# Shorter score lookahead and a re-phased softmax pipeline across the engines in the windowed attention stage

A Trainium2 kernel in raw Bass, reviewed for correctness before it was run.

## The reference

~~~python
import jax, jax.numpy as jnp
from jax import lax
import numpy as np
D_MODEL = 1024
BATCH = 1
SEQ = 1024
DEPTH = 2
GRID_W = 64
CTX_LEN = 256
EPS = 1e-6
NEG_INF = -1e30
LRU_WIDTH = D_MODEL
LRU_HEADS = 16
LRU_BLOCK = LRU_WIDTH // LRU_HEADS
LRU_C = 8.0
CONV_W = 4
CONV_LEFT = 2
FNET_WIDTH = D_MODEL
FNET_GROUPS = 8
FNET_GROUP_DIM = FNET_WIDTH // FNET_GROUPS
L0_IN_WIDTH = 2 * LRU_WIDTH + 2 * FNET_WIDTH
L0_MIX_WIDTH = LRU_WIDTH + FNET_WIDTH
HEAD_DIM = 64
N_Q_HEADS = D_MODEL // HEAD_DIM
N_KV_HEADS = 4
GQA_GROUP = N_Q_HEADS // N_KV_HEADS
Q_WIDTH = N_Q_HEADS * HEAD_DIM
KV_WIDTH = N_KV_HEADS * HEAD_DIM
L1_IN_WIDTH = 2 * Q_WIDTH + 2 * KV_WIDTH
WINDOW = 128
BLOCK = 128
ROPE_BASE = 10000.0
kernel_name = "hybrid_rglru_fourier_window_gqa_ctx_prefix"
def rms_norm(x, g):
    xf = x.astype(jnp.float32)
    y = xf * lax.rsqrt(jnp.mean(xf * xf, axis=-1, keepdims=True) + EPS)
    return (y * g.astype(jnp.float32)).astype(x.dtype)
def modulation(cvec, w_mod, b_mod):
    m = jax.nn.silu(cvec) @ w_mod + b_mod
    return jnp.split(m, 3, axis=-1)
def centred_depthwise_conv(u, w, b):
    n = u.shape[1]
    up = jnp.pad(u, ((0, 0), (CONV_LEFT, CONV_W - 1 - CONV_LEFT), (0, 0)))
    out = b + up[:, 0:n] * w[0]
    for k in range(1, CONV_W):
        out = out + up[:, k:k + n] * w[k]
    return out
def block_diag_linear(u, w, b):
    bsz, n, _ = u.shape
    y = jnp.einsum('bnhd,hde->bnhe', u.reshape(bsz, n, LRU_HEADS, LRU_BLOCK), w)
    return y.reshape(bsz, n, LRU_WIDTH) + b
def rglru_coeffs(u, w_a, b_a, w_x, b_x, lam):
    uf = u.astype(jnp.float32)
    r = jax.nn.sigmoid(block_diag_linear(uf, w_a.astype(jnp.float32), b_a.astype(jnp.float32)))
    i = jax.nn.sigmoid(block_diag_linear(uf, w_x.astype(jnp.float32), b_x.astype(jnp.float32)))
    log_a = -LRU_C * r * jax.nn.softplus(-lam.astype(jnp.float32))
    a = jnp.exp(log_a)
    bterm = jnp.sqrt(-jnp.expm1(2.0 * log_a)) * (i * uf)
    return a, bterm
def linear_scan(a, b, h0):
    b = b.at[:, 0].add(a[:, 0] * h0)
    def combine(lft, rgt):
        return (lft[0] * rgt[0], rgt[0] * lft[1] + rgt[1])
    _, h = lax.associative_scan(combine, (a, b), axis=1)
    return h
def rglru_bidirectional(u_lat, u_ctx, w_a, b_a, w_x, b_x, lam):
    y_lat = None
    y_ctx = None
    for d in range(2):
        ul = u_lat if d == 0 else jnp.flip(u_lat, axis=1)
        uc = u_ctx if d == 0 else jnp.flip(u_ctx, axis=1)
        a_c, b_c = rglru_coeffs(uc, w_a[d], b_a[d], w_x[d], b_x[d], lam[d])
        h_c = linear_scan(a_c, b_c, jnp.zeros_like(b_c[:, 0]))
        a_l, b_l = rglru_coeffs(ul, w_a[d], b_a[d], w_x[d], b_x[d], lam[d])
        h_l = linear_scan(a_l, b_l, h_c[:, -1])
        if d == 1:
            h_c = jnp.flip(h_c, axis=1)
            h_l = jnp.flip(h_l, axis=1)
        y_lat = h_l if y_lat is None else y_lat + h_l
        y_ctx = h_c if y_ctx is None else y_ctx + h_c
    return y_lat, y_ctx
def fourier_mix(u, w_f, b_f):
    bsz, n, _ = u.shape
    ug = u.astype(jnp.float32).reshape(bsz, n, FNET_GROUPS, FNET_GROUP_DIM)
    f = jnp.fft.fft2(ug, axes=(1, 3), norm="ortho").real
    y = jnp.einsum('bngd,gde->bnge', f, w_f.astype(jnp.float32)).reshape(bsz, n, FNET_WIDTH)
    return (y + b_f.astype(jnp.float32)).astype(u.dtype)
def lru_fourier_layer(h_lat, h_ctx, w_in, w_conv, b_conv, w_a, b_a, w_x, b_x, lam,
                      w_f, b_f, w_out, with_ctx_out):
    o1, o2, o3 = LRU_WIDTH, 2 * LRU_WIDTH, 2 * LRU_WIDTH + FNET_WIDTH
    z = h_lat @ w_in
    u_l, g_l, f_l, gf_l = z[..., :o1], z[..., o1:o2], z[..., o2:o3], z[..., o3:]
    if with_ctx_out:
        zc = h_ctx @ w_in
        u_c, g_c, f_c, gf_c = zc[..., :o1], zc[..., o1:o2], zc[..., o2:o3], zc[..., o3:]
    else:
        u_c = h_ctx @ w_in[:, :o1]
    u_l = centred_depthwise_conv(u_l, w_conv, b_conv)
    u_c = centred_depthwise_conv(u_c, w_conv, b_conv)
    r_l, r_c = rglru_bidirectional(u_l, u_c, w_a, b_a, w_x, b_x, lam)
    mix_l = jnp.concatenate([r_l * jax.nn.silu(g_l), fourier_mix(f_l, w_f, b_f) * jax.nn.silu(gf_l)], axis=-1)
    y_lat = mix_l @ w_out
    y_ctx = None
    if with_ctx_out:
        mix_c = jnp.concatenate([r_c * jax.nn.silu(g_c), fourier_mix(f_c, w_f, b_f) * jax.nn.silu(gf_c)], axis=-1)
        y_ctx = mix_c @ w_out
    return y_lat, y_ctx
def axial_rope_tables(n):
    t = jnp.arange(n)
    row = (t // GRID_W).astype(jnp.float32)
    col = (t % GRID_W).astype(jnp.float32)
    half = HEAD_DIM // 2
    freqs = ROPE_BASE ** (-jnp.arange(0, half, 2, dtype=jnp.float32) / half)
    ar = row[:, None] * freqs[None, :]
    ac = col[:, None] * freqs[None, :]
    return jnp.cos(ar), jnp.sin(ar), jnp.cos(ac), jnp.sin(ac)
def rope_1d(x, cos, sin):
    x1, x2 = jnp.split(x, 2, axis=-1)
    cos = cos[None, :, None, :].astype(x.dtype)
    sin = sin[None, :, None, :].astype(x.dtype)
    return jnp.concatenate([x1 * cos - x2 * sin, x2 * cos + x1 * sin], axis=-1)
def axial_rope(x, cos_r, sin_r, cos_c, sin_c):
    half = HEAD_DIM // 2
    return jnp.concatenate([rope_1d(x[..., :half], cos_r, sin_r),
                            rope_1d(x[..., half:], cos_c, sin_c)], axis=-1)
def window_gqa_layer(h_lat, h_ctx, w_in, sink, w_out, with_ctx_out):
    bsz, n, _ = h_lat.shape
    n_ctx = h_ctx.shape[1]
    nb = n // BLOCK
    scale = HEAD_DIM ** -0.5
    o1, o2, o3 = Q_WIDTH, Q_WIDTH + KV_WIDTH, Q_WIDTH + 2 * KV_WIDTH
    z = h_lat @ w_in
    q = z[..., :o1].reshape(bsz, n, N_Q_HEADS, HEAD_DIM)
    k = z[..., o1:o2].reshape(bsz, n, N_KV_HEADS, HEAD_DIM)
    v = z[..., o2:o3].reshape(bsz, n, N_KV_HEADS, HEAD_DIM)
    g = z[..., o3:]
    cos_r, sin_r, cos_c, sin_c = axial_rope_tables(n)
    q = axial_rope(q, cos_r, sin_r, cos_c, sin_c)
    k = axial_rope(k, cos_r, sin_r, cos_c, sin_c)
    zc = h_ctx @ w_in[:, o1:o3]
    k_c = zc[..., :KV_WIDTH].reshape(bsz, n_ctx, N_KV_HEADS, HEAD_DIM)
    v_c = zc[..., KV_WIDTH:].reshape(bsz, n_ctx, N_KV_HEADS, HEAD_DIM)
    sink_f = sink.astype(jnp.float32).reshape(1, 1, N_KV_HEADS, GQA_GROUP, 1, 1)
    qb = q.reshape(bsz, nb, BLOCK, N_KV_HEADS, GQA_GROUP, HEAD_DIM)
    pad = ((0, 0), (BLOCK, BLOCK), (0, 0), (0, 0))
    kp = jnp.pad(k, pad).reshape(bsz, nb + 2, BLOCK, N_KV_HEADS, HEAD_DIM)
    vp = jnp.pad(v, pad).reshape(bsz, nb + 2, BLOCK, N_KV_HEADS, HEAD_DIM)
    kw = jnp.concatenate([kp[:, :-2], kp[:, 1:-1], kp[:, 2:]], axis=2)
    vw = jnp.concatenate([vp[:, :-2], vp[:, 1:-1], vp[:, 2:]], axis=2)
    s_lat = jnp.einsum('bnqkgd,bnskd->bnkgqs', qb, kw).astype(jnp.float32) * scale
    blk = jnp.arange(nb)[:, None, None]
    qpos = blk * BLOCK + jnp.arange(BLOCK)[None, :, None]
    kpos = (blk - 1) * BLOCK + jnp.arange(3 * BLOCK)[None, None, :]
    valid = (jnp.abs(qpos - kpos) <= WINDOW) & (kpos >= 0) & (kpos < n)
    s_lat = jnp.where(valid[None, :, None, None], s_lat, NEG_INF)
    s_ctx = jnp.einsum('bnqkgd,bskd->bnkgqs', qb, k_c).astype(jnp.float32) * scale
    s_sink = jnp.broadcast_to(sink_f, s_lat.shape[:-1] + (1,))
    probs = jax.nn.softmax(jnp.concatenate([s_lat, s_ctx, s_sink], axis=-1), axis=-1)
    p_lat = probs[..., :3 * BLOCK].astype(v.dtype)
    p_ctx = probs[..., 3 * BLOCK:3 * BLOCK + n_ctx].astype(v.dtype)
    o = (jnp.einsum('bnkgqs,bnskd->bnqkgd', p_lat, vw)
         + jnp.einsum('bnkgqs,bskd->bnqkgd', p_ctx, v_c)).reshape(bsz, n, Q_WIDTH)
    y_lat = (o * jax.nn.silu(g)) @ w_out
    y_ctx = None
    if with_ctx_out:
        q_c = (h_ctx @ w_in[:, :o1]).reshape(bsz, n_ctx, N_KV_HEADS, GQA_GROUP, HEAD_DIM)
        g_c = h_ctx @ w_in[:, o3:]
        s_c = jnp.einsum('bqkgd,bskd->bkgqs', q_c, k_c).astype(jnp.float32) * scale
        s_cs = jnp.broadcast_to(sink_f[0], s_c.shape[:-1] + (1,))
        pr = jax.nn.softmax(jnp.concatenate([s_c, s_cs], axis=-1), axis=-1)[..., :n_ctx]
        o_c = jnp.einsum('bkgqs,bskd->bqkgd', pr.astype(v_c.dtype), v_c).reshape(bsz, n_ctx, Q_WIDTH)
        y_ctx = (o_c * jax.nn.silu(g_c)) @ w_out
    return y_lat, y_ctx
def setup_inputs(seed: int = 0) -> dict:
    key = jax.random.key(seed)
    ks = jax.random.split(key, 32)
    f32 = jnp.float32
    d = D_MODEL
    def nrm(k, shape, s):
        return jax.random.normal(k, shape, f32) * s
    a0 = jax.random.uniform(ks[13], (2, LRU_WIDTH), f32, 0.9, 0.999)
    return {
        "x": nrm(ks[0], (BATCH, SEQ, d), 1.0),
        "c": nrm(ks[1], (BATCH, d), 1.0),
        "ctx": nrm(ks[2], (BATCH, CTX_LEN, d), 1.0),
        "c_ctx": nrm(ks[3], (d,), 1.0),
        "l0_w_mod": nrm(ks[4], (d, 3 * d), 0.5 * d ** -0.5),
        "l0_b_mod": nrm(ks[5], (3 * d,), 0.01),
        "l0_g_pre": 1.0 + nrm(ks[6], (d,), 0.05),
        "l0_g_post": 1.0 + nrm(ks[7], (d,), 0.05),
        "l0_w_in": nrm(ks[8], (d, L0_IN_WIDTH), d ** -0.5),
        "l0_w_conv": nrm(ks[9], (CONV_W, LRU_WIDTH), CONV_W ** -0.5),
        "l0_b_conv": nrm(ks[10], (LRU_WIDTH,), 0.01),
        "l0_w_a": nrm(ks[11], (2, LRU_HEADS, LRU_BLOCK, LRU_BLOCK), LRU_BLOCK ** -0.5),
        "l0_b_a": nrm(ks[12], (2, LRU_WIDTH), 0.01),
        "l0_w_x": nrm(ks[14], (2, LRU_HEADS, LRU_BLOCK, LRU_BLOCK), LRU_BLOCK ** -0.5),
        "l0_b_x": nrm(ks[15], (2, LRU_WIDTH), 0.01),
        "l0_lam": jnp.log(a0) - jnp.log1p(-a0),
        "l0_w_f": nrm(ks[16], (FNET_GROUPS, FNET_GROUP_DIM, FNET_GROUP_DIM), FNET_GROUP_DIM ** -0.5),
        "l0_b_f": nrm(ks[17], (FNET_WIDTH,), 0.01),
        "l0_w_out": nrm(ks[18], (L0_MIX_WIDTH, d), L0_MIX_WIDTH ** -0.5),
        "l1_w_mod": nrm(ks[19], (d, 3 * d), 0.5 * d ** -0.5),
        "l1_b_mod": nrm(ks[20], (3 * d,), 0.01),
        "l1_g_pre": 1.0 + nrm(ks[21], (d,), 0.05),
        "l1_g_post": 1.0 + nrm(ks[22], (d,), 0.05),
        "l1_w_in": nrm(ks[23], (d, L1_IN_WIDTH), d ** -0.5),
        "l1_sink": nrm(ks[24], (N_Q_HEADS,), 1.0),
        "l1_w_out": nrm(ks[25], (Q_WIDTH, d), Q_WIDTH ** -0.5),
    }
def reference(x, c, ctx, c_ctx,
              l0_w_mod, l0_b_mod, l0_g_pre, l0_g_post, l0_w_in, l0_w_conv, l0_b_conv,
              l0_w_a, l0_b_a, l0_w_x, l0_b_x, l0_lam, l0_w_f, l0_b_f, l0_w_out,
              l1_w_mod, l1_b_mod, l1_g_pre, l1_g_post, l1_w_in, l1_sink, l1_w_out):
    layers = (
        dict(w_mod=l0_w_mod, b_mod=l0_b_mod, g_pre=l0_g_pre, g_post=l0_g_post),
        dict(w_mod=l1_w_mod, b_mod=l1_b_mod, g_pre=l1_g_pre, g_post=l1_g_post),
    )
    for layer in range(DEPTH):
        p = layers[layer]
        with_ctx_out = layer < DEPTH - 1
        sh_l, sc_l, gt_l = modulation(c, p["w_mod"], p["b_mod"])
        sh_c, sc_c, gt_c = modulation(c_ctx, p["w_mod"], p["b_mod"])
        h_lat = rms_norm(x, p["g_pre"]) * (1.0 + sc_l[:, None, :]) + sh_l[:, None, :]
        h_ctx = rms_norm(ctx, p["g_pre"]) * (1.0 + sc_c) + sh_c
        if layer % 2 == 0:
            y_lat, y_ctx = lru_fourier_layer(h_lat, h_ctx, l0_w_in, l0_w_conv, l0_b_conv,
                                             l0_w_a, l0_b_a, l0_w_x, l0_b_x, l0_lam,
                                             l0_w_f, l0_b_f, l0_w_out, with_ctx_out)
        else:
            y_lat, y_ctx = window_gqa_layer(h_lat, h_ctx, l1_w_in, l1_sink, l1_w_out, with_ctx_out)
        x = x + gt_l[:, None, :] * rms_norm(y_lat, p["g_post"])
        if with_ctx_out:
            ctx = ctx + gt_c * rms_norm(y_ctx, p["g_post"])
    return x
_drawn_inputs = setup_inputs
def setup_inputs(seed=0):
    import zlib
    import numpy as np
    out = dict(_drawn_inputs(seed))
    spreads = {}
    factors = {'l0_b_mod': 4.203,
     'l0_g_pre': 3.086,
     'l0_g_post': 3.997,
     'l0_b_conv': 7.328,
     'l0_b_a': 8.0,
     'l0_b_x': 8.0,
     'l0_b_f': 8.0,
     'l1_b_mod': 3.67,
     'l1_g_pre': 2.893,
     'l1_g_post': 3.944,
     'l1_sink': 64.0}
    for name, (base, spread) in spreads.items():
        noise = np.random.default_rng([zlib.crc32(name.encode()), seed]).standard_normal(out[name].shape)
        drawn = base * np.exp(spread * noise) if base else spread * noise
        out[name] = __import__('jax').numpy.asarray(drawn.astype(out[name].dtype))
    for name, factor in factors.items():
        out[name] = (out[name] * factor).astype(out[name].dtype)
    return out
~~~

## The kernel before

This version passed the check below.

Parts that the change does not touch are left out, as marked.

~~~python
import numpy as np
from contextlib import ExitStack
import concourse.bass as bass
from concourse import mybir
F32 = mybir.dt.float32
F32R = mybir.dt.float32r
ALU = mybir.AluOpType
ACT = mybir.ActivationFunctionType
AX = mybir.AxisListType
P = 128
D = 1024
KT = D // P
N_LAT, N_CTX = 1024, 256
T = N_LAT + N_CTX
TT = T // P
LT = N_LAT // P
EPS = 1e-6
CHUNKS = [(0, 512), (512, 512), (1024, 256)]
GRID_W = 64
HEAD = 64
N_HEADS, N_KV = 16, 4
ROPE_BASE = 10000.0
NEG_INF = -1e30
SCALE = HEAD ** -0.5
CONV_W, CONV_LEFT = 4, 2
CTX_AT = N_LAT + CONV_LEFT
CONV_N = CTX_AT + N_CTX
RAD = N_LAT // P
N_R = RAD // 2 + 1
TAB_AT = {0: 0, 4: 256, 1: 512, 2: 896, 3: 1280, "c0": 1664, "c1": 1920}
TAB_N = 2176
PQ_N = (N_R + 2) * 256
UV_N = (N_R + 2) * P
MOD_C = 192
ROWS = 5 * D
C_CONV, C_BCONV, C_BA, C_BX, C_LAM, C_BF, N_COLS = 0, 4, 5, 7, 9, 11, 12
# ... lines 37 to 39 left out
def with_semaphores(nc, a, stages):
    used = []
    def sem(name):
        used.append(nc.alloc_semaphore(name=name))
# ... lines 44 to 48 left out
def layer0(nc, a):
    ctx = ExitStack()
    with ctx:
        def sb(name, shape, dt=F32):
            return ctx.enter_context(nc.sbuf_tensor(name, shape, dt))
# ... lines 54 to 59 left out
def setup(nc, a, h_hi, h_lo, cols, silu_c):
    ctx = ExitStack()
    with ctx:
        def sb(name, shape, dt=F32):
            return ctx.enter_context(nc.sbuf_tensor(name, shape, dt))
# ... lines 65 to 79 left out
        pm = ctx.enter_context(nc.psum_tensor("pm", [2, 3 * D], F32))
        pt = ctx.enter_context(nc.psum_tensor("pt", [P, 2, 4, P], F32))
# ... lines 82 to 236 left out
def mixers(nc, a, h_hi, h_lo, cols, silu_c):
    ctx = ExitStack()
    with ctx:
        def sb(name, shape, dt=F32):
            return ctx.enter_context(nc.sbuf_tensor(name, shape, dt))
# ... lines 242 to 253 left out
        A, B, C = sb("A", [P, T]), sb("B", [P, T]), sb("C", [P, T])
        E = sb("E", [P, CONV_N])
        H = sb("H", [P, T])
# ... lines 257 to 265 left out
        slab = ctx.enter_context(nc.psum_tensor("slab", [P, 3, 512], F32))
        W = ctx.enter_context(nc.psum_tensor("W", [P, 4, 512], F32))
        W4 = ctx.enter_context(nc.psum_tensor("W4", [P, 512], F32))
# ... lines 269 to 291 left out
        SLAB_U, SLAB_F, SLAB_GF, SLAB_G = range(4)
# ... lines 293 to 703 left out
def out_projection0(nc, a, gs1):
    ctx = ExitStack()
    with ctx:
        def sb(name, shape, dt=F32):
            return ctx.enter_context(nc.sbuf_tensor(name, shape, dt))
# ... lines 709 to 724 left out
        Y = ctx.enter_context(nc.psum_tensor("Y", [P, 2, D], F32))
        TP = ctx.enter_context(nc.psum_tensor("TP", [P, 2, D], F32))
# ... lines 727 to 946 left out
def projections1(nc, a, kd_hi, kd_lo, vs):
    ctx = ExitStack()
    with ctx:
        def sb(name, shape, dt=F32):
            return ctx.enter_context(nc.sbuf_tensor(name, shape, dt))
# ... lines 952 to 957 left out
        R = sb("rope_in", [P, T])
        Z = sb("rope_swap", [P, N_LAT])
        C = sb("rope_cosined", [P, N_LAT])
        H, L = sb("rot_hi", [P, T], F32R), sb("rot_lo", [P, T], F32R)
        G = sb("gate1", [P, N_LAT])
        ident = sb("ident3", [P, P])
        slab = ctx.enter_context(nc.psum_tensor("slab1", [P, 6, 512], F32))
        VP = ctx.enter_context(nc.psum_tensor("VP", [P, 2, 512], F32))
# ... lines 966 to 976 left out
        V_GROUPS = [(0, 4), (4, 4), (8, 2)]
# ... lines 978 to 1027 left out
            sp.wait_ge(qst, 32 * KT)
            sp.wait_ge(gst, 16 * KT)
        @blk.scalar
        def _(act):
            def split(j, use):
                act.wait_ge(w_ld[j], 16 * use + 16)
                nc.scalar.activation(w_hi[:, j].rearrange("p k n -> p (k n)"), wraw[:, j, :], ACT.Copy).then_inc(wh[j], 1)
            split(0, 0)
            for i in range(TT):
                act.wait_ge(h_ld[i % 2], 16 * (i // 2 + 1))
                nc.scalar.activation(h_hi[:, :, i * P:(i + 1) * P], hraw[:, i % 2], ACT.Copy).then_inc(hh, 1)
                if i == 3:
                    split(1, 0)
            for s in range(4):
                if s in (1, 2):
                    act.wait_ge(rl, s)
                elif s == 3:
                    act.wait_ge(vtr, 3)
                for c, (at, n) in enumerate(CHUNKS):
                    act.wait_ge(kv, 3 * s + c + 1)
                    nc.scalar.activation(R[:, at:at + n], slab[:, 3 * (s % 2) + c, 0:n], ACT.Copy).then_inc(kvr, 1)
                split(s % 2, s // 2 + 1)
                if s < 2:
                    act.wait_ge(ro, s + 1)
                    if s == 1:
                        act.wait_ge(kst, 128)
                    nc.scalar.activation(H[:], R[:], ACT.Copy).then_inc(rh, 1)
                else:
                    for g, (t0, n) in enumerate(V_GROUPS):
                        act.wait_ge(vtr, 3 * (s - 2) + g + 1)
                        nc.scalar.activation(v_part(s - 2, t0, n, 0), v_psum(s - 2, g, n), ACT.Copy).then_inc(vh, 1)
            def body(t, first, last):
                if first:
                    act.wait_ge(vtr, 6)
                else:
                    act.wait_ge(rl, t + 2)
                for c in range(2):
                    act.wait_ge(qd, 2 * t + c + 1)
                    nc.scalar.activation(R[:, 512 * c:512 * c + 512], slab[:, c, :], ACT.Copy).then_inc(qr, 1)
                if not last:
                    split(0, t + 3)
                if not first:
                    act.wait_ge(gst, 16 * t)
                for c in range(2):
                    act.wait_ge(gd, 2 * t + c + 1)
                    nc.scalar.activation(G[:, 512 * c:512 * c + 512], slab[:, 3 + c, :], ACT.Tanh, scale=0.5)\
                        .then_inc(gt, 1)
                if not last:
                    split(1, t + 3)
                act.wait_ge(ro, t + 3)
                if first:
                    act.wait_ge(kst, 256)
                else:
                    act.wait_ge(qst, 32 * t)
                nc.scalar.activation(H[:, 0:N_LAT], R[:, 0:N_LAT], ACT.Copy).then_inc(rh, 1)
            loops(act, body)
        @blk.vector
        def _(dve):
            tt = nc.vector.tensor_tensor
            for i in range(1, TT, 2):
                dve.wait_ge(hh, i + 1)
                tt(h_lo[:, :, i * P:(i + 1) * P], hraw[:, 1], v32(h_hi[:, :, i * P:(i + 1) * P]), ALU.subtract)\
                    .then_inc(hl[1], 1)
            dve.wait_ge(par, 48)
            def rotate(ready, value, n):
                dve.wait_ge(ready, value)
                if not (isinstance(n, int) and n == 0):
                    dve.wait_ge(ro, n)
                tt(C[:], R[:, 0:N_LAT], cos[:], ALU.mult).then_inc(rc, 1)
                nc.vector.stream_shuffle(Z[:], R[:, 0:N_LAT], [(i + 16) % 32 for i in range(32)]).then_inc(sw, 1)
                dve.wait_ge(rc, n + 1)
                dve.wait_ge(sw, n + 1)
                dve.wait_ge(rs, n + 1)
                tt(R[:, 0:N_LAT], C[:], Z[:], ALU.add).then_inc(ro, 1)
            rotate(kvr, 3, 0)
            rotate(kvr, 6, 1)
            for s in range(2):
                for g, (t0, n) in enumerate(V_GROUPS):
                    dve.wait_ge(vh, 3 * s + g + 1)
                    tt(v_part(s, t0, n, 1), v_psum(s, g, n), v32(v_part(s, t0, n, 0)), ALU.subtract).then_inc(vl, 1)
            def body(t, first, last):
                rotate(qr, 2 * t + 2, t + 2)
                for c in range(2):
                    dve.wait_ge(gt, 2 * t + c + 1)
                    nc.vector.scalar_tensor_tensor(out=G[:, 512 * c:512 * c + 512], in0=G[:, 512 * c:512 * c + 512],
                                                   scalar=1.0, in1=slab[:, 3 + c, :], op0=ALU.add,
                                                   op1=ALU.mult).then_inc(gg, 1)
            loops(dve, body)
        @blk.gpsimd
        def _(pool):
            tt = nc.gpsimd.tensor_tensor
            def split(j, use):
                pool.wait_ge(wh[j], use + 1)
                tt(w_lo[:, j].rearrange("p k n -> p (k n)"), wraw[:, j, :],
                   v32(w_hi[:, j].rearrange("p k n -> p (k n)")), ALU.subtract).then_inc(wl[j], 1)
            def sines(n):
                pool.wait_ge(sw, n + 1)
                tt(Z[:], Z[:], sin[:], ALU.mult).then_inc(rs, 1)
            split(0, 0)
            for i in range(0, TT, 2):
                pool.wait_ge(hh, i + 1)
                tt(h_lo[:, :, i * P:(i + 1) * P], hraw[:, 0], v32(h_hi[:, :, i * P:(i + 1) * P]), ALU.subtract)\
                    .then_inc(hl[0], 1)
                if i == 4:
                    split(1, 0)
            pool.wait_ge(par, 48)
            for s in range(2):
                split(s, 1)
                sines(s)
                pool.wait_ge(rh, s + 1)
                tt(L[:], R[:], v32(H[:]), ALU.subtract).then_inc(rl, 1)
            split(0, 2)
            split(1, 2)
            def body(t, first, last):
                if not last:
                    split(0, t + 3)
                sines(t + 2)
                if not last:
                    split(1, t + 3)
                pool.wait_ge(rh, t + 3)
                tt(L[:, 0:N_LAT], R[:, 0:N_LAT], v32(H[:, 0:N_LAT]), ALU.subtract).then_inc(rl, 1)
            loops(pool, body)
        @blk.tensor
        def _(pe):
            def product(j, use, c, at, n):
                out = slab[:, 3 * j + c, 0:n]
                for k in range(KT):
                    rhs_hi, rhs_lo = h_hi[:, k, at:at + n], h_lo[:, k, at:at + n]
                    nc.tensor.matmul(out, w_hi[:, j, k, :], rhs_hi, start=(k == 0), stop=False)
                    nc.tensor.matmul(out, w_hi[:, j, k, :], rhs_lo, start=False, stop=False)
                    last = nc.tensor.matmul(out, w_lo[:, j, k, :], rhs_hi, start=False, stop=(k == KT - 1))
                return last
            def transposes(s):
                pe.wait_ge(kvr, 3 * (s + 2) + 3)
                for g, (t0, n) in enumerate(V_GROUPS):
                    if 3 * s + g >= 2:
                        pe.wait_ge(vl, 3 * s + g - 1)
                    for i in range(n):
                        last = nc.tensor.transpose(VP[:, (3 * s + g) % 2, i * P:(i + 1) * P], R[:, (t0 + i) * P:(t0 + i + 1) * P],
                                                   ident[:])
                    last.then_inc(vtr, 1)
            for s in range(4):
                pe.wait_ge(wl[s % 2], s // 2 + 1)
                for c, (at, n) in enumerate(CHUNKS):
                    if s == 0:
                        tiles = (at + n) // P
                        pe.wait_ge(hl[0], (tiles + 1) // 2)
                        pe.wait_ge(hl[1], tiles // 2)
                    if s >= 2:
                        pe.wait_ge(kvr, 3 * (s - 2) + c + 1)
                    product(s % 2, s // 2, c, at, n).then_inc(kv, 1)
                if s == 3:
                    pe.wait_ge(par, 48)
                    transposes(0)
            def body(t, first, last):
                pe.wait_ge(wl[0], t + 3)
                for c in range(2):
                    if first:
                        pe.wait_ge(kvr, 9)
                    else:
                        pe.wait_ge(qr, 2 * (t - 1) + c + 1)
                    product(0, t + 2, c, 512 * c, 512).then_inc(qd, 1)
                if first:
                    transposes(1)
                pe.wait_ge(wl[1], t + 3)
                for c in range(2):
                    if not first:
                        pe.wait_ge(gg, 2 * (t - 1) + c + 1)
                    product(1, t + 2, c, 512 * c, 512).then_inc(gd, 1)
            loops(pe, body)
N_HD = 4
WIN = 5
AHEAD = 10
def attention(nc, a, kd_hi, kd_lo, vs):
    ctx = ExitStack()
    with ctx:
        def sb(name, shape, dt=F32):
            return ctx.enter_context(nc.sbuf_tensor(name, shape, dt))
        sem = a["sem"]
        NB = LT
        vw = sb("v_window", [P, 2, 3, N_KV, P], F32R)
        q = sb("q_parts", [P, 2, N_HEADS, P], F32R)
        pr = sb("probs", [P, 4, N_HD, WIN * P])
        pt_hi, pt_lo = sb("pt_hi", [P, WIN, 512], F32R), sb("pt_lo", [P, WIN, 512], F32R)
        ost = sb("o_out", [P, 2, N_KV, N_HD * P])
        mask = sb("mask", [P, (2 * WIN - 1) * P])
        sink, nsink = sb("sink", [P, N_HEADS]), sb("nsink", [P, N_HEADS])
        nm, es, rsum, den, rden = (sb(n, [P, 4, N_HD]) for n in ("neg_max", "sink_term", "row_sum", "denom", "rdenom"))
        ident = sb("ident4", [P, P])
        S = ctx.enter_context(nc.psum_tensor("S", [P, 2, 1024], F32))
        TB = ctx.enter_context(nc.psum_tensor("TB", [P, 2, 512], F32))
        O = ctx.enter_context(nc.psum_tensor("O", [P, 2, 512], F32))
        par, nsk = sem("att_par"), sem("neg_sink")
        v_ld = [sem("v_window0"), sem("v_window1")]
        q_ld = [sem("q_loaded0"), sem("q_loaded1")]
        sd, td, ed = sem("scores"), sem("scaled_max"), sem("exp_done")
        sa, se, dn, rc, pn = sem("sink_minus_max"), sem("sink_exp"), sem("denom_done"), sem("rdenom_done"), sem("normalised")
        tr, ph, pl, pv = sem("p_transposed"), sem("pt_hi_done"), sem("pt_lo_done"), sem("value_product")
        oe, ost_s = sem("o_copied"), [sem("o_stored0"), sem("o_stored1")]
        blk = ctx.enter_context(nc.Block())
        def loops(eng, body):
            body(0, 0)
            with eng.Fori(0, NB // 2 - 2) as j:
                body(2 * j + 1, 1)
                body(2 * j + 2, 0)
            body(NB - 3, 1)
            body(NB - 2, 0)
            body(NB - 1, 1)
        def is_block(b, n):
            return isinstance(b, int) and b == n
        def tiles(b):
            return WIN - 1 if is_block(b, 0) or is_block(b, NB - 1) else WIN
        def tiles_before(b):
            return 0 if is_block(b, 0) else 20 * b - 4
        def n_par(b, u, x):
            return (tiles(b) * u + x) % 2
        def head_steps(b):
            return range(tiles(b) - N_HD, tiles(b))
        def take(head, b, j):
            if j < N_HEADS:
                head(b, j)
            elif not is_block(b, NB - 1):
                head(b + 1, j - N_HEADS)
        def row(b, buf):
            return buf[..., 0:tiles(b) * P]
        @blk.sync
        def _(sp):
            def load_q(b, s):
                for v in range(2):
                    for c in range(2):
                        sp.dma_start(v32(q[HEAD * v:HEAD * (v + 1), s]).rearrange("d (p c h) n -> d c p h n", p=2, c=2)[:, c],
                                     a["qT"][b, v, HEAD * c:HEAD * (c + 1)].rearrange("d (p h) n -> d p h n", p=2))\
                            .then_inc(q_ld[s], 16)
            def load_v(b, s):
                sp.dma_start(v32(vw[:, s]), v32(vs[:, bass.ds(b - 1, 3)])).then_inc(v_ld[s], 16)
            load_q(0, 0)
            sp.dma_start(sink[:], a["sink"]).then_inc(par, 16)
            sp.dma_start(mask[:], a["mask"]).then_inc(par, 16)
            sp.dma_start(ident[:], a["ident"]).then_inc(par, 16)
            load_q(1, 1)
            load_v(1, 1)
            def body(b, s):
                if not isinstance(b, int) or b < NB - 2:
                    sp.wait_ge(sd, 16 * b + 16)
                    load_q(b + 2, s)
                if not isinstance(b, int) or b < NB - 3:
                    sp.wait_ge(pv, tiles_before(b + 1))
                    load_v(b + 2, s)
                sp.wait_ge(oe, 4 * b + 4)
                sp.dma_start(a["oT"][b], ost[:, s]).then_inc(ost_s[s], 16)
            loops(sp, body)
            for s in range(2):
                sp.wait_ge(ost_s[s], 8 * NB)
        @blk.scalar
        def _(act):
            def head(b, j):
                u, h = j // 4, j % 4
                act.wait_ge(td, 16 * b + j + 1)
                r = row(b, pr[:, u, h, :])
                nc.scalar.activation(r, r, ACT.Exp, bias=nm[:, u, h:h + 1], scale=-1.0,
                                     accum_out=rsum[:, u, h:h + 1]).then_inc(ed, 1)
                if h % 2 == 1:
                    act.wait_ge(sa, 8 * b + j // 2 + 1)
                    nc.scalar.activation(es[:, u, h - 1:h + 1], es[:, u, h - 1:h + 1], ACT.Exp).then_inc(se, 1)
            def copy_o(b, s, u):
                act.wait_ge(pv, tiles_before(b) + tiles(b) * (u + 1))
                if u == 0 and not (isinstance(b, int) and b < 2):
                    act.wait_ge(ost_s[s], 8 * (b - s))
                nc.scalar.activation(ost[:, s, u, :], O[:, u % 2, :], ACT.Copy).then_inc(oe, 1)
            for j in range(AHEAD - 2):
                head(0, j)
            def body(b, s):
                for u in range(4):
                    for x in range(tiles(b)):
                        n = tiles_before(b) + tiles(b) * u + x
                        act.wait_ge(tr, n + 1)
                        if u:
                            act.wait_ge(pv, n + 1 - tiles(b))
                        elif not is_block(b, 0):
                            before = 4 if is_block(b, 1) else 5
                            act.wait_ge(pv, tiles_before(b) - before + min(x + 1, before))
                        nc.scalar.activation(pt_hi[:, x, :], TB[:, n_par(b, u, x), :], ACT.Copy).then_inc(ph, 1)
                        if x in head_steps(b):
                            take(head, b, 4 * u + head_steps(b).index(x) + AHEAD - 2)
                        if x == 1:
                            if u:
                                copy_o(b, s, u - 1)
                            elif not is_block(b, 0):
                                copy_o(b - 1, 1 - s, 3)
            loops(act, body)
            copy_o(NB - 1, 1, 3)
        @blk.vector
        def _(dve):
            tt = nc.vector.tensor_tensor
            dve.wait_ge(par, 48)
            nc.vector.tensor_scalar(nsink[:], sink[:], -1.0, None, ALU.mult).then_inc(nsk, 1)
            dve.wait_ge(nsk, 1)
            def head_waits(b, j):
                dve.wait_ge(sd, 16 * b + j + 1)
                if not is_block(b, 0):
                    dve.wait_ge(tr, tiles_before(b - 1) + tiles(b - 1) * (j // 4 + 1))
            def head(b, j):
                u, h = j // 4, j % 4
                at = P if tiles(b) == WIN else 2 * P
                m = mask[:, WIN * P:] if is_block(b, NB - 1) else mask[:, P:WIN * P] if is_block(b, 0) else mask[:, 0:WIN * P]
                nc.vector.tensor_tensor_reduce(
                    out=row(b, pr[:, u, h, :]), in0=S[:, j % 2, at:768], in1=m, scale=-SCALE, scalar=nsink[:, j:j + 1],
                    op0=ALU.add, op1=ALU.min, accum_out=nm[:, u, h:h + 1]).then_inc(td, 1)
                if h % 2 == 1:
                    dve.wait_ge(td, 16 * b + j + 1)
                    tt(es[:, u, h - 1:h + 1], nm[:, u, h - 1:h + 1], sink[:, j - 1:j + 1], ALU.add).then_inc(sa, 1)
            def denominators(b, j):
                u, h = j // 4, j % 4
                at = slice(h - 1, h + 1)
                dve.wait_ge(se, 8 * b + j // 2 + 1)
                if not is_block(b, 0):
                    dve.wait_ge(pn, 16 * b + j + 1 - 16)
                tt(den[:, u, at], es[:, u, at], rsum[:, u, at], ALU.add).then_inc(dn, 1)
                dve.wait_ge(dn, 8 * b + j // 2 + 1)
                nc.vector.reciprocal(rden[:, u, at], den[:, u, at]).then_inc(rc, 1)
            for j in range(AHEAD - 1):
                head_waits(0, j)
                head(0, j)
                if j % 2 == 0 and 2 <= j < AHEAD - 2:
                    denominators(0, j - 1)
            def body(b, s):
                for u in range(4):
                    for x in range(tiles(b)):
                        n = tiles_before(b) + tiles(b) * u + x
                        k = x - head_steps(b)[0]
                        if k >= 0:
                            take(head_waits, b, 4 * u + k + AHEAD - 1)
                        dve.wait_ge(ph, n + 1)
                        tt(pt_lo[:, x, :], TB[:, n_par(b, u, x), :], v32(pt_hi[:, x, :]), ALU.subtract).then_inc(pl, 1)
                        if k >= 0:
                            take(head, b, 4 * u + k + AHEAD - 1)
                        if k in (0, 2):
                            take(denominators, b, 4 * u + k + AHEAD - 3)
            loops(dve, body)
        @blk.gpsimd
        def _(pool):
            def pair(b, j):
                u, h = j // 4, j % 4
                pool.wait_ge(rc, 8 * b + j // 2 + 1)
                rows = row(b, pr[:, u, h - 1:h + 1, :])
                nc.gpsimd.tensor_tensor(rows, rows, rden[:, u, h - 1:h + 1].unsqueeze(2).to_broadcast(rows.shape),
                                        ALU.mult).then_inc(pn, 2)
            for j in range(1, AHEAD - 3, 2):
                pair(0, j)
            def body(b, s):
                for u in range(4):
                    for k in (0, 2):
                        take(pair, b, 4 * u + k + AHEAD - 3)
            loops(pool, body)
        @blk.tensor
        def _(pe):
            def scores(b, j, s):
                u = j // 4
                if j == 0:
                    pe.wait_ge(q_ld[s], 32 * (b - s) + 64)
                if not (is_block(b, 0) and j < 2):
                    pe.wait_ge(td, 16 * b + j - 1)
                n = (tiles(b) - 2) * P
                at = 0 if is_block(b, 0) else (b - 1) * P
                for out, start, size in ((S[:, j % 2, 512 - n:512], at, n), (S[:, j % 2, 512:768], N_LAT, N_CTX)):
                    nc.tensor.matmul(out, q[:, s, j, :], kd_hi[:, u, bass.ds(start, size)], start=True, stop=False)
                    last = nc.tensor.matmul(out, q[:, s, j, :], kd_lo[:, u, bass.ds(start, size)], start=False, stop=True)
                last.then_inc(sd, 1)
            def values(b, s, u, x):
                n = tiles_before(b) + tiles(b) * u + x
                pe.wait_ge(pl, n + 1)
                if x == 0 and not (is_block(b, 0) and u < 2):
                    pe.wait_ge(oe, 4 * b + u - 1)
                if tiles(b) == WIN and x == 0 and u == 0:
                    pe.wait_ge(v_ld[s], 8 * b + 8 * s)
                left = tiles(b) - 2
                if x >= left:
                    v = vs[:, LT + x - left, u, :]
                elif tiles(b) == WIN:
                    v = vw[:, s, x, u, :]
                else:
                    v = vs[:, x if b == 0 else NB - 2 + x, u, :]
                out = O[:, u % 2, :]
                nc.tensor.matmul(out, v, pt_hi[:, x, :], start=(x == 0), stop=False)
                nc.tensor.matmul(out, v, pt_lo[:, x, :], start=False, stop=(x == tiles(b) - 1)).then_inc(pv, 1)
            pe.wait_ge(par, 48)
            for j in range(AHEAD):
                scores(0, j, 0)
            def body(b, s):
                for u in range(4):
                    for x in range(tiles(b)):
                        n = tiles_before(b) + tiles(b) * u + x
                        if x == 0:
                            pe.wait_ge(pn, 16 * b + 4 * u + 4)
                        if not (is_block(b, 0) and u == 0 and x < 2):
                            pe.wait_ge(pl, n - 1)
                        for h in range(N_HD):
                            last = nc.tensor.transpose(TB[:, n_par(b, u, x), h * P:(h + 1) * P],
                                                       pr[:, u, h, x * P:(x + 1) * P], ident[:])
                        last.then_inc(tr, 1)
                        j = 4 * u + x - head_steps(b)[0] + AHEAD
                        if x in head_steps(b) and j < N_HEADS:
                            scores(b, j, s)
                        elif x in head_steps(b) and not is_block(b, NB - 1):
                            scores(b + 1, j - N_HEADS, 1 - s)
                        if x >= 1:
                            values(b, s, u, x - 1)
                    values(b, s, u, tiles(b) - 1)
            loops(pe, body)
def out_projection1(nc, a):
    ctx = ExitStack()
    with ctx:
        def sb(name, shape, dt=F32):
            return ctx.enter_context(nc.sbuf_tensor(name, shape, dt))
        sem = a["sem"]
        wo_hi, wo_lo = sb("wo1_hi", [P, KT, D], F32R), sb("wo1_lo", [P, KT, D], F32R)
        wr = sb("wr1", [P, 2, D])
        oraw = sb("o_raw", [P, 2, 2, KT, P])
        graw = sb("g_raw", [P, 2, KT, P])
        m_hi, m_lo = sb("m1_hi", [P, 2, KT, P], F32R), sb("m1_lo", [P, 2, KT, P], F32R)
        gpb = sb("gpb1", [P, D])
        xt = sb("xt5", [P, 2, D])
        out = sb("out_tiles", [P, 2, D])
        junk = sb("junk5", [P, D])
        st = sb("st5", [P, 3, 2])
        eps = sb("eps5", [P, 1])
        Y = ctx.enter_context(nc.psum_tensor("Y1", [P, 2, D], F32))
        par, wr_ld = sem("out1_par"), [sem("wo1_loaded0"), sem("wo1_loaded1")]
        woh, wol = sem("wo1_hi_done"), [sem("wo1_lo_pool"), sem("wo1_lo_dve")]
        m_ld = [sem("o_loaded0"), sem("o_loaded1")]
        os_ = sem("o_summed")
        md, mh, ml = sem("mixed1"), sem("m1_hi_done"), sem("m1_lo_done")
        x_ld = [sem("x5_loaded0"), sem("x5_loaded1")]
        yd = sem("y1_product")
        y1, y2, y3, yn, xd = sem("y1_sum"), sem("y1_root"), sem("y1_rstd"), sem("y1_scaled"), sem("out_ready")
        ost, es = [sem("out_stored0"), sem("out_stored1")], sem("eps5_set")
        blk = ctx.enter_context(nc.Block())
        def loops(eng, body):
            body(0, 0, True, False)
            body(1, 1, False, False)
            with eng.Fori(1, LT // 2 - 1) as j:
                body(2 * j, 0, False, False)
                body(2 * j + 1, 1, False, False)
            body(LT - 2, 0, False, False)
            body(LT - 1, 1, False, True)
        def early(t):
            return isinstance(t, int) and t < 2
        @blk.sync
        def _(sp):
            def load(t, s):
                if not early(t):
                    sp.wait_ge(ml, t - 1)
                for part in range(2):
                    for c in range(2):
                        sp.dma_start(oraw[HEAD * c:HEAD * (c + 1), s, part].rearrange("d (p h) n -> d p (h n)", p=2),
                                     a["oT"][t, HEAD * part:HEAD * (part + 1)].rearrange("d (p c) n -> d c p n", c=2)[:, c])\
                            .then_inc(m_ld[s], 16)
                sp.dma_start(graw[:, s], a["sgT"][t]).then_inc(m_ld[s], 16)
                if not early(t):
                    sp.wait_ge(xd, t - 1)
                sp.dma_start(xt[:, s, :], a["x1"][bass.ds(t * P, P), :]).then_inc(x_ld[s], 16)
            def store(t, s):
                sp.wait_ge(xd, t + 1)
                sp.dma_start(a["out"][0, bass.ds(t * P, P), :], out[:, s, :]).then_inc(ost[s], 16)
            load(0, 0)
            for k in range(KT):
                if k >= 2:
                    sp.wait_ge(wol[k % 2], k // 2)
                sp.dma_start(wr[:, k % 2, :], a["w_out1"][k]).then_inc(wr_ld[k % 2], 16)
            sp.dma_start(gpb[:], a["gp"][1, 0:1].partition_broadcast(P)).then_inc(par, 16)
            load(1, 1)
            def body(t, s, first, last):
                if not first and not last:
                    load(t + 1, 1 - s)
                if not first:
                    store(t - 1, 1 - s)
            loops(sp, body)
            store(LT - 1, 1)
            for s in range(2):
                sp.wait_ge(ost[s], 8 * LT)
        @blk.scalar
        def _(act):
            def split(t, s):
                act.wait_ge(md, t + 1)
                if not early(t):
                    act.wait_ge(yd, t - 1)
                nc.scalar.activation(m_hi[:, s], oraw[:, s, 0], ACT.Copy).then_inc(mh, 1)
            def epilogue(t, s):
                act.wait_ge(yd, t + 1)
                nc.scalar.activation(junk[:], Y[:, s, :], ACT.Square, accum_out=st[:, 0, s:s + 1]).then_inc(y1, 1)
                act.wait_ge(y1, t + 1)
                nc.scalar.activation(st[:, 1, s:s + 1], st[:, 0, s:s + 1], ACT.Sqrt, bias=eps[:, 0:1],
                                     scale=1.0 / D).then_inc(y2, 1)
            split(0, 0)
            for k in range(KT):
                act.wait_ge(wr_ld[k % 2], 16 * (k // 2 + 1))
                nc.scalar.activation(wo_hi[:, k, :], wr[:, k % 2, :], ACT.Copy).then_inc(woh, 1)
            split(1, 1)
            act.wait_ge(es, 1)
            def body(t, s, first, last):
                if not first:
                    epilogue(t - 1, 1 - s)
                    if not last:
                        split(t + 1, 1 - s)
            loops(act, body)
            epilogue(LT - 1, 1)
        @blk.vector
        def _(dve):
            tt, stt = nc.vector.tensor_tensor, nc.vector.scalar_tensor_tensor
            nc.vector.memset(eps[:], EPS).then_inc(es, 1)
            def mix(t, s):
                dve.wait_ge(m_ld[s], 40 * (t - s) + 80)
                tt(oraw[:, s, 0], oraw[:, s, 0], oraw[:, s, 1], ALU.add).then_inc(os_, 1)
                dve.wait_ge(os_, t + 1)
                stt(out=oraw[:, s, 0], in0=oraw[:, s, 0], scalar=0.5, in1=graw[:, s], op0=ALU.mult, op1=ALU.mult)\
                    .then_inc(md, 1)
            def epilogue(t, s):
                dve.wait_ge(y2, t + 1)
                nc.vector.reciprocal(st[:, 2, s:s + 1], st[:, 1, s:s + 1]).then_inc(y3, 1)
                dve.wait_ge(y3, t + 1)
                if not early(t):
                    dve.wait_ge(ost[s], 8 * (t - s))
                stt(out=out[:, s, :], in0=Y[:, s, :], scalar=st[:, 2, s:s + 1], in1=gpb[:], op0=ALU.mult,
                    op1=ALU.mult).then_inc(yn, 1)
            mix(0, 0)
# ... lines 1553 to 1638 left out
def build(nc, a):
    def layer1():
        with nc.sbuf_tensor("gs1", [P, 2, KT, 2], F32) as gs1:
            out_projection0(nc, a, gs1)
        with ExitStack() as ctx:
            kd_hi, kd_lo = (ctx.enter_context(nc.sbuf_tensor(n, [P, N_KV, T], F32R)) for n in ("kd_hi", "kd_lo"))
            vs = ctx.enter_context(nc.sbuf_tensor("vs", [P, TT, N_KV, P], F32R))
# ... lines 1646 to 1650 left out
def kernel(**inputs):
# ... lines 1652 to 1691 left out
    for name, v in list(arrays.items()):
        arrays[name] = v = np.ascontiguousarray(v)
        a[name] = nc.dram_tensor("in_" + name, v.shape, F32, kind="ExternalInput").ap()
    for name, shape in (("gp", (2, 2, D)), ("mod1", (2, 2 * KT, MOD_C)), ("mixT", (2 * KT, P, T)),
                        ("x1", (N_LAT, D)), ("hT1", (TT, P, KT, P)), ("qT", (LT, 2, P, KT, P)), ("sgT", (LT, P, KT, P)),
                        ("oT", (LT, P, N_KV, N_HD * P))):
        a[name] = nc.dram_tensor(name, shape, F32, kind="Internal").ap()
    a["out"] = nc.dram_tensor("out", (1, N_LAT, D), F32, kind="ExternalOutput").ap()
# ... lines 1700 to 1703 left out
~~~

## The change

The change lowers the lookahead of the score products in `attention` from ten heads to eight, so scores are computed closer to where their probabilities are consumed. The Vector and Scalar engines each move one head closer to the Tensor engine: Vector now handles the head whose scores the Tensor engine issues in the same step, and Scalar runs one head behind Vector. Denominators and the Pool normalisation move to the odd steps, so a pair of heads is finished as soon as its second exponential is done. Prologue counts are adjusted to match.

~~~diff
--- before.py
+++ after.py
@@ -1196,9 +1196,9 @@
                     product(1, t + 2, c, 512 * c, 512).then_inc(gd, 1)
             loops(pe, body)
 N_HD = 4
 WIN = 5
-AHEAD = 10
+AHEAD = 8
 def attention(nc, a, kd_hi, kd_lo, vs):
     ctx = ExitStack()
     with ctx:
         def sb(name, shape, dt=F32):
@@ -1293,9 +1293,9 @@
                 act.wait_ge(pv, tiles_before(b) + tiles(b) * (u + 1))
                 if u == 0 and not (isinstance(b, int) and b < 2):
                     act.wait_ge(ost_s[s], 8 * (b - s))
                 nc.scalar.activation(ost[:, s, u, :], O[:, u % 2, :], ACT.Copy).then_inc(oe, 1)
-            for j in range(AHEAD - 2):
+            for j in range(AHEAD - 1):
                 head(0, j)
             def body(b, s):
                 for u in range(4):
                     for x in range(tiles(b)):
@@ -1307,9 +1307,9 @@
                             before = 4 if is_block(b, 1) else 5
                             act.wait_ge(pv, tiles_before(b) - before + min(x + 1, before))
                         nc.scalar.activation(pt_hi[:, x, :], TB[:, n_par(b, u, x), :], ACT.Copy).then_inc(ph, 1)
                         if x in head_steps(b):
-                            take(head, b, 4 * u + head_steps(b).index(x) + AHEAD - 2)
+                            take(head, b, 4 * u + head_steps(b).index(x) + AHEAD - 1)
                         if x == 1:
                             if u:
                                 copy_o(b, s, u - 1)
                             elif not is_block(b, 0):
@@ -1344,9 +1344,9 @@
                     dve.wait_ge(pn, 16 * b + j + 1 - 16)
                 tt(den[:, u, at], es[:, u, at], rsum[:, u, at], ALU.add).then_inc(dn, 1)
                 dve.wait_ge(dn, 8 * b + j // 2 + 1)
                 nc.vector.reciprocal(rden[:, u, at], den[:, u, at]).then_inc(rc, 1)
-            for j in range(AHEAD - 1):
+            for j in range(AHEAD):
                 head_waits(0, j)
                 head(0, j)
                 if j % 2 == 0 and 2 <= j < AHEAD - 2:
                     denominators(0, j - 1)
@@ -1355,15 +1355,15 @@
                     for x in range(tiles(b)):
                         n = tiles_before(b) + tiles(b) * u + x
                         k = x - head_steps(b)[0]
                         if k >= 0:
-                            take(head_waits, b, 4 * u + k + AHEAD - 1)
+                            take(head_waits, b, 4 * u + k + AHEAD)
                         dve.wait_ge(ph, n + 1)
                         tt(pt_lo[:, x, :], TB[:, n_par(b, u, x), :], v32(pt_hi[:, x, :]), ALU.subtract).then_inc(pl, 1)
                         if k >= 0:
-                            take(head, b, 4 * u + k + AHEAD - 1)
-                        if k in (0, 2):
-                            take(denominators, b, 4 * u + k + AHEAD - 3)
+                            take(head, b, 4 * u + k + AHEAD)
+                        if k in (1, 3):
+                            take(denominators, b, 4 * u + k + AHEAD - 2)
             loops(dve, body)
         @blk.gpsimd
         def _(pool):
             def pair(b, j):
@@ -1371,14 +1371,14 @@
                 pool.wait_ge(rc, 8 * b + j // 2 + 1)
                 rows = row(b, pr[:, u, h - 1:h + 1, :])
                 nc.gpsimd.tensor_tensor(rows, rows, rden[:, u, h - 1:h + 1].unsqueeze(2).to_broadcast(rows.shape),
                                         ALU.mult).then_inc(pn, 2)
-            for j in range(1, AHEAD - 3, 2):
+            for j in range(1, AHEAD - 2, 2):
                 pair(0, j)
             def body(b, s):
                 for u in range(4):
-                    for k in (0, 2):
-                        take(pair, b, 4 * u + k + AHEAD - 3)
+                    for k in (1, 3):
+                        take(pair, b, 4 * u + k + AHEAD - 2)
             loops(pool, body)
         @blk.tensor
         def _(pe):
             def scores(b, j, s):
~~~

## The check

The check is the build for the chip, then a run in the instruction-level simulator with its race detector on. The run must end, and the outputs must be finite and agree with the reference within bounds. The ways it can end:

A. it passes
B. a data race: two accesses to the same memory (SBUF, PSUM or DRAM) that nothing orders, a PSUM bank conflict among them
C. a semaphore race: a wait that different increments can meet, or an increment or clear that is not ordered with a wait and can change what the wait sees
D. deadlock or hang: instructions wait on each other for ever, whether the build finds the cycle, the simulator stops, or the run times out
E. NaN or inf turns up in an output or on the way
F. wrong values: finite, but they differ from the reference by more than the check allows
G. a read of memory that was never written or still holds another tile's data, or an access out of bounds
H. the build refuses the kernel: no space, an operand or instruction that the hardware rules do not allow, or a check of the builder such as low-precision accumulation
I. the chip stops the program with an error

## The review, before the run

With `AHEAD = 8` and `NB = 8`, `tiles(0) = 4` and `head_steps(0)` is 0..3. For block 0 each engine's prologue must therefore end exactly where its body begins.

**Scores (PE).** The prologue issues heads 0..7. The body issues `4 * u + x - head_steps(b)[0] + AHEAD`, so it starts at 8. This is contiguous. `pe.wait_ge(td, 16 * b + j - 1)` asks only for heads up to j-2, which Vector finished earlier. S is protected.

**Head reduction (Vector).** The prologue is `range(AHEAD)`, heads 0..7. The body starts at `4 * u + k + AHEAD` = 8. Vector now waits for the `sd` of the same step. PE issues those scores after that step's transposes and before `values(x-1)`, so no cycle arises.

**Exponentials (Scalar).** The prologue is `range(AHEAD - 1)`, heads 0..6. The body starts at 7. Each head's `td` and `sa` come from the previous Vector step. Contiguous and safe.

**Normalisation (Pool).** The prologue `range(1, AHEAD - 2, 2)` gives pairs 1, 3, 5. The body `4 * u + k + AHEAD - 2` with k in (1, 3) gives 7, 9, and so on. Contiguous, provided `rc` is supplied.

**Denominators (Vector).** This is the place that deserves the least trust. The prologue guard is unchanged: `if j % 2 == 0 and 2 <= j < AHEAD - 2`. With `AHEAD = 8` it admits j = 2 and 4, so it runs `denominators(0, 1)` and `denominators(0, 3)`. The iteration j = 6 fails `6 < 6`. The body's first call, at u = 0, k = 1, is `4*0 + 1 + 6` = 7. `denominators(0, 5)` is never issued. In the old version the guard admitted 2, 4, 6 and the body began at `AHEAD - 3` = 7, so pairs 1, 3, 5, 7 were contiguous.

Counting semaphores from there:
- After the prologue `dn` = 2 and `rc` = 2.
- Pool's `pair(0, 5)` executes `pool.wait_ge(rc, 8 * b + j // 2 + 1)`, which is `rc >= 3`, and stops there.
- PE starts block 0: `pn >= 4` is met by pairs 1 and 3. Transposes for x = 0 and 1 and scores 8 and 9 go out.
- Scalar runs head 7, which makes `se` = 4.
- Vector does x = 0 (head 8), then x = 1 (head 9), then `denominators(0, 7)`. The wait `se >= 4` passes and the add raises `dn` to 3.
- The next line is `dve.wait_ge(dn, 8 * b + j // 2 + 1)`, which is `dn >= 4`. Only this Vector function increments `dn`, and Vector is the engine that waits. It can never be met.
- `pl` stays at 2. PE stops at `values(0, 0, 0, 2)` with `pl >= 3`, Scalar stops at head 10 with `td >= 11`, and Sync stops at `oe`.

No other engine increments `dn`, and all of `attention` is shown, so nothing compensates.

**Could something else fire first?** Up to this point:
- TB halves alternate and are guarded by `pe.wait_ge(pl, n - 1)`.
- `pr` rows in block 0 are first uses, and the in-place exponential follows `td`.
- `es` goes Vector to Scalar to Vector through `sa` and `se`.
- Head 7's `rsum` precedes `se` on Scalar's in-order queue. The existing structure already depends on this.
- Each of these semaphores has one incrementing engine, and none is cleared here.
- Head 5's unnormalised rows are never transposed, because PE would first need `pn >= 8` at u = 1. No wrong value or NaN reaches an output before the stop.

**Steady state.** Denominators at k = 1 and 3 follow the exponentials of k = 0 and 2. Pairs up to 4u+7 are ready before PE starts row u+1. `pr` reuse in the next block waits on `tr`. `q` loading still waits on `sd`. These would be sound if the prologue were complete.

**Build.** No shape, dtype, allocation or operand form changes.

A 1%, B 1%, C 0.5%, D 96%, E 0.5%, F 0.5%, G 0.25%, H 0.25%, I 0%.

Forecast: D

## The result

The version deadlocked.

~~~text
DeadlockException: Deadlock detected!
simulate(): machine quiescent with 16 timeline(s) still parked — deadlock:
  core 0 I-5276: parked on SemWait { wait: SyncWait { sync_type: semaphore, id: 175, ant_name: Some("scores"), wait_mode: sem_ge_imm, wait_value: Some(16), wait_reg: None }, receive_overhead_ns: 0 }
  core 0 I-5449: parked on DeviceAcquire { device: Engine { engine: Activation, component: WAIT_STAGE }, role: OTHER, parts: DeviceParts { mask: 65535, mode: 0 } }
  core 0 I-5449: parked on SemWait { wait: SyncWait { sync_type: semaphore, id: 176, ant_name: Some("scaled_max"), wait_mode: sem_ge_imm, wait_value: Some(11), wait_reg: None }, receive_overhead_ns: 8 }
  core 0 I-5451: parked on DeviceAcquire { device: Engine { engine: Activation, component: WAIT_STAGE }, role: OTHER, parts: DeviceParts { mask: 65535, mode: 0 } }
  core 0 I-6362: parked on SemWait { wait: SyncWait { sync_type: semaphore, id: 180, ant_name: Some("denom_done"), wait_mode: sem_ge_imm, wait_value: Some(4), wait_reg: None }, receive_overhead_ns: 7 }
  core 0 I-6364: parked on DeviceAcquire { device: Engine { engine: DVE, component: WAIT_STAGE }, role: OTHER, parts: DeviceParts { mask: 65535, mode: 0 } }
  core 0 I-7380: parked on SemWait { wait: SyncWait { sync_type: semaphore, id: 181, ant_name: Some("rdenom_done"), wait_mode: sem_ge_imm, wait_value: Some(3), wait_reg: None }, receive_overhead_ns: 8 }
  core 0 I-7613: parked on DeviceAcquire { device: Engine { engine: PE, component: WAIT_STAGE }, role: OTHER, parts: DeviceParts { mask: 65535, mode: 0 } }
  core 0 I-7613: parked on SemWait { wait: SyncWait { sync_type: semaphore, id: 185, ant_name: Some("pt_lo_done"), wait_mode: sem_ge_imm, wait_value: Some(3), wait_reg: None }, receive_overhead_ns: 29 }
  core 0 I-7614: parked on DeviceAcquire { device: Engine { engine: PE, component: WAIT_STAGE }, role: OTHER, parts: DeviceParts { mask: 65535, mode: 0 } }
  core 0 I-7616: parked on DeviceAcquire { device: Engine { engine: PE, component: WAIT_STAGE }, role: OTHER, parts: DeviceParts { mask: 65535, mode: 0 } }
  core 0 I-7617: parked on DeviceAcquire { device: Engine { engine: PE, component: WAIT_STAGE }, role: OTHER, parts: DeviceParts { mask: 65535, mode: 0 } }
  core 0 I-7619: parked on DeviceAcquire { device: Engine { engine: PE, component: WAIT_STAGE }, role: OTHER, parts: DeviceParts { mask: 65535, mode: 0 } }
  Core 0: DVE waits for an instruction of its own.
  The program has branches, so an instruction said to be still to come may never run.
[cut]
~~~

## The repair

A later version passed the same check. Against the failing version:

~~~diff
--- before.py
+++ after.py
@@ -1342,19 +1342,19 @@
                 dve.wait_ge(se, 8 * b + j // 2 + 1)
                 if not is_block(b, 0):
                     dve.wait_ge(pn, 16 * b + j + 1 - 16)
                 tt(den[:, u, at], es[:, u, at], rsum[:, u, at], ALU.add).then_inc(dn, 1)
                 dve.wait_ge(dn, 8 * b + j // 2 + 1)
                 nc.vector.reciprocal(rden[:, u, at], den[:, u, at]).then_inc(rc, 1)
             for j in range(AHEAD):
                 head_waits(0, j)
                 head(0, j)
-                if j % 2 == 0 and 2 <= j < AHEAD - 2:
+                if j % 2 == 0 and j >= 2:
                     denominators(0, j - 1)
             def body(b, s):
                 for u in range(4):
                     for x in range(tiles(b)):
                         n = tiles_before(b) + tiles(b) * u + x
                         k = x - head_steps(b)[0]
                         if k >= 0:
                             take(head_waits, b, 4 * u + k + AHEAD)
                         dve.wait_ge(ph, n + 1)
~~~

## Why

**The fault.** The change moves the step at which the Vector engine's body runs its denominators, so that the body still begins at head 7, but it leaves the prologue guard that must reach that head, and the lower `AHEAD` shortens what the guard admits:

- The guard, untouched, is `if j % 2 == 0 and 2 <= j < AHEAD - 2:`, followed by `denominators(0, j - 1)`.
- The body now says `if k in (1, 3):` and `take(denominators, b, 4 * u + k + AHEAD - 2)`.

With `AHEAD` at 10 the guard admitted j = 2, 4 and 6, which gave pairs ending at heads 1, 3 and 5. The old body began at 0 + 10 - 3 = 7.

With `AHEAD` at 8 the guard admits only j = 2 and 4, which gives heads 1 and 3. The body begins at 0 + 1 + 8 - 2 = 7. `denominators(0, 5)` is never issued.

**How the message comes about.** Vector's prologue leaves `dn` and `rc` at 2.

- Pool runs pairs 1 and 3, which bring `pn` to 4. Its prologue pair 5 then needs `rc >= 3`. This is the line `rdenom_done` with value 3.
- The Tensor engine passes `pn >= 4` and starts block 0.
- Vector, at u = 0 and x = 1, subtracts the second tile (`pl` = 2), reduces head 9 (`td` = 10), and enters `denominators(0, 7)`. Scalar's head 7 has made `se` = 4, so the add runs and makes `dn` = 3.
- The next line, `dve.wait_ge(dn, 8 * b + j // 2 + 1)`, asks for 4. This is the line `denom_done` with value 4.

In code order the waiter is Vector in `denominators(0, 7)`. The only instructions left that raise `dn` are the adds in later calls on Vector's own stream, the next being head 9 at k = 3, and all of them lie behind the wait. So Vector waits for itself, and the tool says so: "DVE waits for an instruction of its own." The reciprocal that would release Pool's earlier `pair(0, 5)` also stands just after this wait.

The rest follows from Vector's stop:

- The Tensor engine runs on through the fourth tile's transposes and the scores of head 11, then waits in `values(0, 0, 0, 2)` for `pl >= 3`. This is `pt_lo_done` with value 3.
- Scalar, at x = 3, reaches head 10 and waits for `td >= 11`. This is `scaled_max` with value 11.
- Sync waits at the top of its block-0 body for `sd >= 16`, and only twelve heads have been scored. This is `scores` with value 16.

**The repair.** Its one changed line is `if j % 2 == 0 and j >= 2:`. Over `range(AHEAD)` with eight heads it admits j = 2, 4 and 6, hence pairs ending at 1, 3 and 5. `dn` and `rc` leave the prologue at 3. Head 7's add then makes `dn` 4, its wait passes, and Pool's pair 5 finds `rc` at 3. The added call can finish: it needs `se >= 3`, which comes from Scalar's prologue head 5, and Vector has already reduced that head by j = 6.

This is a cure, because the missing denominators for heads 4 and 5 are now computed. Lowering the wait values instead would only hide the gap: by the code, Pool's `pair(0, 5)` would then read `rden` entries that nothing had written (not run).

The repaired version that passed keeps every other line of the change, so no other correction was needed to remove the stop. The runs do not show whether the new phasing is faster.

## On a chip

The chip would hang as well, because by the code no remaining instruction outside Vector's own blocked stream can raise `dn` to 4. The Trainium skill's page "Debugging Trainium Hangs" names unsatisfiable semaphore waits as a cause of kernel hangs; no chip run is shown.

## The review in hindsight

The review was right, and it named both the cause and the outcome. The step that decided it was listing each engine's prologue indices beside the first index of its body. For denominators that gave 1 and 3 followed by 7, where the old version had 1, 3, 5 and then 7. It then carried the gap through `dn` = 3 against a wait for 4, and the tool printed that same wait.

One detail is wrong. The review says "Sync stops at `oe`", but the tool shows a wait on `scores` for 16. In Sync's block-0 body `sp.wait_ge(sd, 16 * b + 16)` stands before the `oe` wait, and Vector, the only other engine that waits on `sd`, is parked elsewhere. Reading that body from its first line would have shown it. The slip does not touch the cause or the forecast.

## What to carry to other kernels

When the depth of a software pipeline changes, list for every engine and every stage the last index the prologue issues and the first index the body issues, and require them to be consecutive in that stage's own step (here two heads for the denominators). Include the guards inside prologue loops that the edit left alone, since their bounds may depend on the same constant. Where a wait value is computed from an index, one skipped call leaves the count one increment short, and an engine that waits on its own counter then stops for good if nothing else supplies that increment.
